# A change to a kernel

A Trainium2 kernel in Tile. Each change is traced through the code before it is run; then its result is given, and at the end why.

## The inputs

From the reference program:

~~~python
D_MODEL = 1024
BATCH = 1
SEQ = 128
DEPTH = 2
DEC_BATCH = 1
DEC_SEQ = 512
PAST_LEN = 256
GRID_W = 64
D_FF = 2816
N_MOD = 9
NORM_EPS = 1e-6
CHUNK = 128
D_SSM = 256
SSM_HEADS = 4
SSM_HEAD_DIM = 64
SSM_STATE = 128
SSM_GROUPS = 2
SSM_CONV = 3
SSM_CONV_CH = D_SSM + 2 * SSM_GROUPS * SSM_STATE
SSM_IN = D_SSM + SSM_CONV_CH + 2 * SSM_HEADS
D_HY = 256
HY_ORDER = 2
HY_CONV = 3
HY_BANDS = 16
HY_EMB = 1 + 2 * HY_BANDS
HY_HIDDEN = 64
HY_FAST_DECAY = 0.3
HY_SLOW_DECAY = 1.5
HY_TARGET = 1e-2
HY_IN = (HY_ORDER + 1) * D_HY
HY_FILT = 2 * HY_ORDER * D_HY
D_RET = 256
RET_HEADS = 4
RET_HEAD_DIM = 64
RET_IN = 4 * D_RET
ATT_HEADS = 4
ATT_KV_HEADS = 2
HEAD_DIM = 64
D_ATT = ATT_HEADS * HEAD_DIM
ATT_IN = D_ATT + 2 * ATT_KV_HEADS * HEAD_DIM
WINDOW = 128
ATT_BLOCK = 128
ROPE_BASE = 10000.0
D_MIX = D_SSM + D_HY + D_RET + D_ATT
D_IN = SSM_IN + HY_IN + RET_IN + ATT_IN
kernel_name = 'hybrid_ssd_hyena_retention_swa_prefix_trunk'
~~~

The reference program's inputs, by name, type and shape:

~~~text
x_prompt: float32 [1, 128, 1024]
x_sample: float32 [1, 512, 1024]
cache_k: float32 [1, 2, 256, 2, 64]
cache_v: float32 [1, 2, 256, 2, 64]
state_ssd: float32 [1, 2, 2, 4, 128, 64]
state_ret: float32 [1, 2, 2, 4, 64, 64]
c: float32 [1, 1024]
c_ctx: float32 [1024]
w_mod: float32 [2, 1024, 9216]
b_mod: float32 [2, 9216]
norm_w: float32 [2, 3, 1024]
ffn_w_in: float32 [2, 2, 1024, 5632]
ffn_w_out: float32 [2, 2, 2816, 1024]
mix_w_in: float32 [2, 1024, 3336]
mix_w_out: float32 [2, 1024, 1024]
ssd_conv_w: float32 [2, 3, 768]
ssd_conv_b: float32 [2, 768]
ssd_dt_bias: float32 [2, 2, 4]
ssd_a_log: float32 [2, 2, 4]
ssd_d: float32 [2, 4]
ssd_norm_w: float32 [2, 256]
hy_conv_w: float32 [2, 3, 768]
hy_conv_b: float32 [2, 768]
hy_w1: float32 [2, 33, 64]
hy_b1: float32 [2, 64]
hy_w2: float32 [2, 64, 64]
hy_b2: float32 [2, 64]
hy_w3: float32 [2, 64, 1024]
hy_freq: float32 [2, 64]
hy_bias: float32 [2, 2, 256]
ret_decay_logit: float32 [2, 2, 4]
ret_gn_w: float32 [2, 256]
attn_q_norm: float32 [2, 64]
attn_k_norm: float32 [2, 64]
attn_sink: float32 [2, 4]
~~~

## The kernel

This version passes the check below. Parts that the changes do not touch are left out, as marked.

~~~python
import math
from contextlib import ExitStack, contextmanager
import numpy as np
import concourse.bass as bass
import concourse.tile as tile
from concourse import mybir
from concourse.masks import make_identity
F32 = mybir.dt.float32
F32R = mybir.dt.float32r
AF = mybir.ActivationFunctionType
ALU = mybir.AluOpType
AX = mybir.AxisListType
PSUM = bass.MemoryType.PSUM
ADD, SUB, MUL, MAX, MIN, POW = ALU.add, ALU.subtract, ALU.mult, ALU.max, ALU.min, ALU.pow
NL = 2
EPS = 1e-6
NEG = -1.0e30
GCOLS = ((0, 128, 0), (128, 320, 1)), ((0, 320, 1),)
FFN_CHUNKS = (5, 5, 5, 4, 3), (4, 4, 4, 4, 3, 3)
KMAIN = 19
def coff(c):
    return 0 if c == 0 else 129 + 128 * (c - 1)
class PCols:
    def __init__(self):
        self.n = 0
        for name, w in (
            ("norm_w", 24), ("b_mod", 72), ("ssd_cw", 18), ("ssd_cb", 6), ("hy_cw", 18), ("hy_cb", 6),
            ("ssd_nw", 2), ("gn_w", 2), ("dt_bias", 1), ("hy_b1", 1), ("hy_b2", 1), ("hy_fr", 1),
            ("a_log", 8), ("d_skip", 4), ("sink", 4), ("dlog", 8), ("dlog2", 4),
        ):
            setattr(self, name, slice(self.n, self.n + w))
            self.n += w
PC = PCols()
_c1 = 6.28125
_c2 = math.floor((2.0 * math.pi - _c1) * 2.0**21) / 2.0**21
TWO_PI = (_c1, _c2, 2.0 * math.pi - _c1 - _c2)
class Trunk:
    def __init__(self, ctx, tc, I, O, tap=None):
        self.ctx, self.tc, self.nc, self.I, self.O = ctx, tc, tc.nc, I, O
        self.tap = tap or (lambda name, ap: None)
    def tt(self, out, a, b, op):
        self.nc.vector.tensor_tensor(out, a, b, op=op)
    def ts(self, out, a, s1, op0, s2=None, op1=None):
        if s2 is None:
            self.nc.vector.tensor_scalar(out, a, s1, None, op0=op0)
        else:
            self.nc.vector.tensor_scalar(out, a, s1, s2, op0=op0, op1=op1)
    def stt(self, out, a, s, b, op0, op1):
        self.nc.vector.scalar_tensor_tensor(out, a, s, b, op0=op0, op1=op1)
    def act(self, out, in_, f, **k):
        self.nc.scalar.activation(out, in_, f, **k)
    def acopy(self, out, in_):
        self.nc.scalar.copy(out, in_)
    def ccopy(self, out, in_):
        if CGACT:
            self.acopy(out, in_)
        else:
            self.nc.vector.tensor_copy(out, in_)
    def dma(self, out, in_):
        self.nc.sync.dma_start(out=out, in_=in_)
    def mm(self, out, lhsT, rhs, start=True, stop=True, **k):
        return self.nc.tensor.matmul(out, lhsT=lhsT, rhs=rhs, start=start, stop=stop, **k)
    def tr(self, out, in_):
        n = in_.shape[0]
        b = in_.base_partition()
        self.nc.tensor.transpose(out, in_, self.ident[b : b + n, b : b + n])
    def mx(self, *shape):
        t = self.mxp.tile([128, 512], F32, tag="mx", name="mx")
        return self.shaped(t, shape)
    @staticmethod
    def shaped(t, shape):
        n = int(np.prod(shape))
        t = t[:, :n]
        if len(shape) == 2:
            t = t.rearrange("p (a b) -> p a b", a=shape[0])
        elif len(shape) == 3:
            t = t.rearrange("p (a b c) -> p a b c", a=shape[0], b=shape[1])
        elif len(shape) == 4:
            t = t.rearrange("p (a b c d) -> p a b c d", a=shape[0], b=shape[1], c=shape[2])
        return t
    def small(self, shape, tag, bufs=2, dt=F32):
        return self.sp.tile(shape, dt, tag=tag, name=tag, bufs=bufs)
    def rsqrt(self, out, in_, scale):
        n = in_.shape[0]
        w = int(np.prod(in_.shape[1:]))
        v = self.small([128, 8], "rsq", bufs=4)
        self.ts(v[:n, :w], in_, scale, MUL, EPS, ADD)
        self.nc.gpsimd.tensor_tensor(out, v[:n, :w], self.mhalf[:n, :w], op=POW)
    def setup(self):
        tc, nc, ctx, I = self.tc, self.nc, self.ctx, self.I
        pool = lambda name, bufs=1, **k: ctx.enter_context(tc.tile_pool(name=name, bufs=bufs, **k))
# ... lines 92 to 99 left out
        self.ident = cp.tile([128, 128], F32, name="ident")
        make_identity(nc, self.ident)
        self.ones = cp.tile([128, 128], F32, name="ones")
        nc.gpsimd.memset(self.ones, 1.0)
        self.mhalf = cp.tile([128, 8], F32, name="mhalf")
        nc.gpsimd.memset(self.mhalf, -0.5)
        self.sel = cp.tile([128, 2], F32, name="sel")
        self.dma(self.sel, I["sel"])
        cond = cp.tile([128, 8, 2], F32, name="cond")
# ... lines 109 to 113 left out
        for li in range(NL):
            t = cp.tile([128, PC.n], F32, name=f"par{li}")
# ... lines 116 to 118 left out
        self.hw = [[cp.tile([128, 8, 322 if g == 0 else 320], F32R, name=f"h{p}{g}") for g in range(2)] for p in "hl"]
        self.hh, self.hl = ([[self.hw[p][g][:, m, 0:320] for g in range(2)] for m in range(8)] for p in range(2))
        self.mod = [cp.tile([128, 72, 2], F32, name=f"mod{li}") for li in range(NL)]
        self.sc = [cp.tile([128, 3, 8, 2], F32, name=f"sc{li}") for li in range(NL)]
        self.gate = [cp.tile([128, 3, 8, 2], F32, name=f"gate{li}") for li in range(NL)]
    def ring(self, name, n=640, dt=F32):
        return self.ringp.tile([128, n], dt, tag="ring", name=name)
    def xnew(self):
        t = [self.ring(f"x{m}") for m in range(8)]
        self.x = [[t[m][:, 320 * g : 320 * g + 320] for g in range(2)] for m in range(8)]
    def xload(self, src, behind=False):
        for g in range(2):
            for m in range(8):
                i = self.nc.sync.dma_start(out=self.x[m][g], in_=src[m, :, g * 320 : (g + 1) * 320])
                if behind:
                    self.tc.keep_in_program_order(i)
    def xspill(self, li, g):
        if g == 0:
            self.xd = self.drp.tile([8, 128, 640], F32, name=f"xd{li}")
        for m in range(8):
            self.dma(self.xd[m, :, g * 320 : (g + 1) * 320], self.x[m][g])
    def setup_mix(self, cp):
        I = self.I
        self.tri = cp.tile([128, 2, 128], F32, name="tri")
        self.dma(self.tri, I["tri"])
        self.amask = cp.tile([128, 640], F32, name="amask")
        self.dma(self.amask, I["amask"])
        self.rope = cp.tile([128, 2, 4, 64], F32, name="rope")
        self.dma(self.rope, I["rope"])
        self.lag = cp.tile([128, 2, 128], F32, name="lag")
        self.dma(self.lag, I["lag"])
        self.ramp = cp.tile([128, 4], F32, name="ramp")
        self.dma(self.ramp, I["ramp"])
    @contextmanager
    def tmp(self):
        with self.tc.tile_pool(name="tmp", bufs=2, side="right", reuse_waits="tile") as self.tp:
            yield
    def modulation_start(self, li, idx, pool, blocks=range(4)):
        pm = self.par[li]
        for cb in blocks:
            cb += 4 * idx
            ps = self.mx(256)
            for kh in range(2):
                raw = pool.tile([128, 1024], F32, tag="wms", name="wms", bufs=WMS)
# ... lines 163 to 166 left out
            row = pool.tile([128, 256], F32, tag="modrow", name="modrow", bufs=2)
# ... lines 168 to 174 left out
    def mod_finish(self, li, idx, first, count):
        pm = self.par[li]
        m = self.mod[li][:, 8 * idx + first : 8 * idx + first + count, :]
        n, what = divmod(idx, 3)
        if what == 1:
            nw = pm[:, PC.norm_w][:, 8 * n + first : 8 * n + first + count].unsqueeze(2).to_broadcast([128, count, 2])
            self.stt(self.sc[li][:, n, first : first + count], m, 1.0, nw, ADD, MUL)
        elif what == 2:
            self.ts(self.gate[li][:, n, first : first + count], m, 1.0 if n == 1 else 0.5, MUL)
    def condb_start(self, pool):
        cb = pool.tile([128, 2, 1024], F32, name="condb", bufs=1)
        for j in range(4):
            row = self.ring("condrow")[:1, :512]
            self.dma(row, self.I["condr"][j : j + 1])
            ps = self.mx(512)
            self.mm(ps, self.ones[0:1, :], row)
            self.act(cb[:, j // 2, 512 * (j % 2) : 512 * (j % 2) + 512], ps, AF.Silu)
        return cb
    def modulation(self, todo, pool, tiles=range(8), bufs=2, pin=False, cb=None):
        nc = self.nc
        if cb is None:
            cb = pool.tile([128, 2, 1024], F32, name="condb", bufs=1)
            self.dma(cb, self.I["condb"])
            self.act(cb, cb, AF.Silu)
        for li, idx in todo:
            for mt in tiles:
                mt += 8 * idx
                raw = pool.tile([128, 1024], F32, tag="wm", name="wm", bufs=bufs)
                self.dma(raw, self.I["wmodT"][li, mt])
                for st in range(2):
                    junk = pool.tile([128, 1024], mybir.dt.bfloat16, tag="wmj", name="wmj", bufs=1)
                    i = self.modpiece(junk, raw, cb[:, st], self.mod[li][:, mt, st : st + 1])
                    if pin:
                        self.tc.keep_in_program_order(i)
                        if st == 0:
                            yield
                self.tt(self.mod[li][:, mt], self.mod[li][:, mt],
                        self.par[li][:, PC.b_mod][:, mt : mt + 1].to_broadcast([128, 2]), ADD)
                if idx % 3 == 1:
                    self.mod_finish(li, idx, mt - 8 * idx, 1)
                elif mt == 8 * idx + 7:
                    self.mod_finish(li, idx, 0, 8)
                yield
    def modpiece(self, junk, raw, cb, out):
        return self.nc.vector.tensor_tensor_reduce(junk, raw, cb, 1.0, 0.0, op0=MUL, op1=ADD, accum_out=out)
    def square(self, m, g, adder=None):
        if m == 0 and g not in self.ssum:
            self.ssum[g] = self.tp.tile([128, 320], F32, tag="nsum", name="nsum", bufs=2), set()
        s, seen = self.ssum[g]
        if m in seen:
            return
        seen.add(m)
        if m == 0:
            self.act(s, self.x[m][g], AF.Square)
        else:
            sq = self.tp.tile([128, 320], F32, tag="nt", name="nsq", bufs=2)
            self.act(sq, self.x[m][g], AF.Square)
            (adder or (self.nc.vector if g and m > 5 else self.nc.gpsimd)).tensor_tensor(s, s, sq, op=ADD)
    def norm_stats(self, g, adder, pin):
# ... lines 234 to 243 left out
        dg = self.tp.tile([128, 320], F32, tag="nt", name="ndg", bufs=2)[:64].rearrange("p (a b) -> p a b", a=5)
# ... lines 245 to 248 left out
        return pb
    def shifts(self, li, n):
        sh = self.mod[li][:, 24 * n : 24 * n + 8, :]
        self.acopy(self.hw[0][0][:, :, 320:322], sh)
        self.tt(self.hw[1][0][:, :, 320:322], sh, self.hw[0][0][:, :, 320:322].bitcast(F32), SUB)
    def norm(self, li, n, g, adder=None, pin=False):
        pb = self.norm_stats(g, adder or self.nc.gpsimd, pin)
        yield
        for m in range(0, 8, 2):
            t = self.ring("nx").rearrange("p (a b) -> p a b", a=2)
            for i in range(2):
                for a, b, st in GCOLS[g]:
                    self.stt(t[:, i, a:b], self.x[m + i][g][:, a:b], self.sc[li][:, n, m + i, st : st + 1], pb[:, a:b], MUL, MUL)
            hi = self.hw[0][g][:, m : m + 2, 0:320]
            self.acopy(hi, t)
            self.tt(self.hw[1][g][:, m : m + 2, 0:320], t, hi.bitcast(F32), SUB)
    def norm7(self, li, n, g):
        pb = self.norm_stats(g, self.nc.gpsimd, False)
        yield
        self.V[g] = []
        for m in range(0, 8, 2):
            t = self.ring("nv").rearrange("p (a b) -> p a b", a=2)
            for i in range(2):
                for a, b, st in GCOLS[g]:
                    self.stt(t[:, i, a:b], self.x[m + i][g][:, a:b], self.sc[li][:, n, m + i, st : st + 1], pb[:, a:b], MUL, MUL)
                    self.act(t[:, i, a:b], t[:, i, a:b], AF.Identity, bias=self.mod[li][:, 24 * n + m + i, st : st + 1])
            self.split(self.hw[0][g][:, m : m + 2, 0:320], self.hw[1][g][:, m : m + 2, 0:320], t)
            self.V[g].append(t)
    def sums(self, j):
        b11, b21, b12, b22 = (self.V[g][j + 2 * i] for g in range(2) for i in range(2))
        T = lambda p, i: self.T[p][:, 2 * j : 2 * j + 2, i]
        self.tt(b11, b12, b11, SUB)
        self.tt(b12, b12, b22, SUB)
        self.split(T(0, 0), T(1, 0), b12)
        self.tt(b22, b22, b11, SUB)
        self.split(T(0, 1), T(1, 1), b22)
        self.tt(b21, b21, b22, SUB)
        self.split(T(0, 2), T(1, 2), b21)
    def split(self, hi, lo, t):
        self.acopy(hi, t)
        self.tt(lo, t, hi.bitcast(F32), SUB)
    def rawload(self, src, n):
        raw = self.wp.tile([128, 1024], F32, tag="raw", name="raw", bufs=RB)[:, :n]
        self.dma(raw, src)
        return raw
    def wload(self, src, n):
        return self.wsplit(self.rawload(src, n))
    def wsplit(self, t):
        n = int(np.prod(t.shape[1:]))
        hi = self.wp.tile([128, 1024], F32R, tag="hi", name="hi", bufs=WB)[:, :n]
        lo = self.wp.tile([128, 1024], F32R, tag="lo", name="lo", bufs=WB)[:, :n]
        self.acopy(hi, t)
        self.tt(lo, t, hi.bitcast(F32), SUB)
        return hi, lo
    def mm3(self, ps, parts):
        last = len(parts) - 1
        for k, (wh, wl, h, l) in enumerate(parts):
            self.mm(ps, wh, h, start=k == 0, stop=False)
            self.mm(ps, wh, l, start=False, stop=False)
            self.mm(ps, wl, h, start=False, stop=k == last)
    def unit(self, w, g, M=128, shifts=True):
        n = 322 if shifts and g == 0 else 320
        ps = self.mmp.tile([128, 512], F32, tag="mm", name="mm")[:M, :n]
        hi, lo = w
        self.mm3(ps, [(hi[:, k * M : (k + 1) * M], lo[:, k * M : (k + 1) * M],
                       self.hw[0][g][:, k, :n], self.hw[1][g][:, k, :n]) for k in range(8)])
        return ps
    def factor(self, which):
        if which in ("B11", "B21", "B22", "T1"):
            o, g = {"B11": (0, 0), "B21": (4, 0), "T1": (0, 1), "B22": (4, 1)}[which]
            return [(self.hh[j + o][g], self.hl[j + o][g]) for j in range(4)]
        return [[self.T[p][:, j, ("T3", "T2", "T4").index(which)] for p in range(2)] for j in range(4)]
    def product(self, ps, w, half, which, first, last):
        for j, (h, l) in enumerate(self.factor(which)):
            c = slice(512 * half + 128 * j, 512 * half + 128 * j + 128)
            k = {} if first else {"skip_group_check": True}
            self.mm(ps, w[0][:, c], h, start=first and j == 0, stop=False, **k)
            self.mm(ps, w[0][:, c], l, start=False, stop=False, **k)
            self.mm(ps, w[1][:, c], h, start=False, stop=j == 3, **k)
    def accumulate(self, li, n, m, g, ps):
        for a, b, st in GCOLS[g]:
            xs = self.x[m][g][:, a:b]
            self.stt(xs, ps[:, a:b], self.gate[li][:, n, m, st : st + 1], xs, MUL, ADD)
    def ffn(self, li, w, todo, rate, after_group, ahead=()):
        I, n = self.I, 2 * w
        ff = 0
        with self.tc.tile_pool(name="ffn", bufs=2, side="right", reuse_waits="tile") as mp, self.tmp(), \
                self.tc.tile_pool(name="mods", bufs=1, side="right", reuse_waits="tile") as modp:
            mods = self.modulation(todo, modp, bufs=MBUF, pin=PIN) if todo else iter(())
            credit = 0.0
            for ci, nk in enumerate(FFN_CHUNKS[0]):
                G = []
                for f in range(ff, ff + nk):
                    wg, wu = (ahead[i] if 2 * f + i < len(ahead) else self.wload(I["ffnin"][li, w, 2 * f + i], 1024)
                              for i in range(2))
                    gh = self.ring("gh", 640, F32R)
                    gl = self.ring("gl", 640, F32R)
                    for g in range(2):
                        c = slice(320 * g, 320 * g + 320)
                        pg = self.unit(wg, g)
                        if g == 0:
                            cg = mp.tile([128, 2, 2], F32, tag="cg", name="cg", bufs=3)
                            self.ccopy(cg[:, 0], pg[:, 320:322])
                        t = mp.tile([128, 320], F32, tag="sg", name="sg", bufs=3)
# ... lines 353 to 357 left out
                        p = mp.tile([128, 320], F32, tag="gu", name="gu")
# ... lines 359 to 361 left out
                        self.tt(gl[:, c], p, gh[:, c].bitcast(F32), SUB)
                        credit += 2.0 if ci == 0 else rate
                        while credit >= 1.0:
                            next(mods, None)
                            credit -= 1.0
                    G.append([(gh[:, 320 * g : 320 * g + 320], gl[:, 320 * g : 320 * g + 320]) for g in range(2)])
                if ci == len(FFN_CHUNKS[0]) - 1:
                    for _ in mods:
                        pass
                if ci < len(FFN_CHUNKS[0]) - 1:
                    for m in range(8):
                        hi, lo = self.wload(I["ffnoutA"][li, w, m, :, ff * 128 : (ff + nk) * 128], nk * 128)
                        for g in range(2):
                            ps = self.mmp.tile([128, 512], F32, tag="mm", name="mm")[:, :320]
                            self.mm3(ps, [(hi[:, k * 128 : (k + 1) * 128], lo[:, k * 128 : (k + 1) * 128]) + G[k][g]
                                          for k in range(nk)])
                            self.accumulate(li, n, m, g, ps)
                        next(mods, None)
                else:
                    ws = [self.wload(I["ffnoutB"][li, w, b], 1024) for b in range(3)]
                    for g in range(2):
                        for m in range(8):
                            if g and m == NPOS:
                                next(done, None)
                            ps = self.mmp.tile([128, 512], F32, tag="mm", name="mm")[:, :320]
                            parts = []
                            for k in range(nk):
                                b, j = divmod(m * nk + k, 8)
                                parts.append((ws[b][0][:, j * 128 : (j + 1) * 128],
                                              ws[b][1][:, j * 128 : (j + 1) * 128]) + G[k][g])
# ... lines 392 to 394 left out
                        if g:
                            next(done, None)
                        done = after_group(g)
                        next(done, None)
                    next(done, None)
                ff += nk
    def quad(self, li, w, f, sp, mp, halves):
        nc = self.nc
        gate, up = (self.rawload(self.I["ffnin"][li, w, 2 * f + i], 1024) for i in range(2))
        a11, a12, a21, a22 = gate[:, :512], gate[:, 512:], up[:, :512], up[:, 512:]
        sa = sp.tile([128, 2, 512], F32, tag="sa", name="sa", bufs=1)
        sb = sp.tile([128, 2, 512], F32, tag="sb", name="sb", bufs=SB)
        add = self.tt
        ab = self.wsplit(gate)
        add(sa[:, 0], a21, a11, SUB)
        add(sb[:, 0], a21, a22, ADD)
        add(sa[:, 1], sb[:, 0], a11, SUB)
        add(sb[:, 1], a12, sa[:, 1], SUB)
        new = lambda pool, tag, name: pool.tile([128, 512], F32, tag=tag, name=name)[:, :320]
        A, B, C = new(self.mmp, "mm", "mm"), new(self.mxp, "mx", "mb"), new(self.mxp, "mx", "mc")
        sg = mp.tile([128, 640], F32, tag="sg", name="sg", bufs=2)
        def copied(ps, name):
            t = mp.tile([128, 320], F32, tag="cp", name=name, bufs=CB)
            self.acopy(t, ps)
            return t
        self.product(B, ab, 1, "B21", True, True)
        self.product(A, ab, 0, "B11", True, False)
        p1 = copied(A, "p1")
        self.tt(sg[:, :320], B, p1, ADD)
        self.act(sg[:, :320], sg[:, :320], AF.Silu)
        wa = self.wsplit(sa.rearrange("p a b -> p (a b)"))
        self.product(C, wa, 0, "T3", True, False)
        p7 = copied(C, "p7")
        yield
        w4 = self.wsplit(a22)
        self.product(A, wa, 1, "T2", False, False)
        q = copied(A, "q")
        self.product(C, w4, 0, "T4", False, True)
        self.tt(q, C, q, ADD)
        self.tt(sg[:, :320], q, sg[:, :320], MUL)
        gh = self.ring("gh", 640, F32R)
        gl = self.ring("gl", 640, F32R)
        if halves:
            self.split(gh[:, :320], gl[:, :320], sg[:, :320])
        yield
        wb = self.wsplit(sb.rearrange("p a b -> p (a b)"))
        self.product(A, wb, 0, "T1", False, False)
        self.tt(p7, A, p7, ADD)
        yield
        self.product(A, wb, 1, "B22", False, True)
        self.act(sg[:, 320:], A, AF.Silu)
        self.tt(sg[:, 320:], p7, sg[:, 320:], MUL)
        o = 320 if halves else 0
        self.split(gh[:, o:], gl[:, o:], sg[:, o:])
        self.G.append([(gh[:, 320 * g : 320 * g + 320], gl[:, 320 * g : 320 * g + 320]) for g in range(2)])
    def ffn7(self, li, w, todo, rate, after_group):
        I, n = self.I, 2 * w
        pool = lambda name: self.tc.tile_pool(name=name, bufs=2, side="right", reuse_waits="tile")
        with pool("ws") as sp, pool("ffn") as mp, pool("mods") as modp, self.tmp():
            mods = self.modulation(todo, modp, bufs=MBUF, pin=PIN) if todo else iter(())
            credit = 0.0
            self.G = []
            def finish(q):
                for _ in q:
                    pass
            def down(ff, nk):
                G, self.G = self.G[:nk], self.G[nk:]
                for m in range(8):
                    hi, lo = self.wload(I["ffnoutA"][li, w, m, :, ff * 128 : (ff + nk) * 128], nk * 128)
                    for g in range(2):
                        ps = self.mmp.tile([128, 512], F32, tag="mm", name="mm")[:, :320]
                        self.mm3(ps, [(hi[:, k * 128 : (k + 1) * 128], lo[:, k * 128 : (k + 1) * 128]) + G[k][g]
                                      for k in range(nk)])
                        self.accumulate(li, n, m, g, ps)
                    next(mods, None)
            def direct(f):
                ws = [self.wload(I["ffnin"][li, w, 2 * f + i], 1024) for i in range(2)]
                sg = mp.tile([128, 640], F32, tag="sg", name="sg", bufs=2)
                gh = self.ring("gh", 640, F32R)
                gl = self.ring("gl", 640, F32R)
                for g in range(2):
                    c = slice(320 * g, 320 * g + 320)
                    self.act(sg[:, c], self.unit(ws[0], g, shifts=False), AF.Silu)
                    self.tt(sg[:, c], self.unit(ws[1], g, shifts=False), sg[:, c], MUL)
                    self.split(gh[:, c], gl[:, c], sg[:, c])
                self.G.append([(gh[:, 320 * g : 320 * g + 320], gl[:, 320 * g : 320 * g + 320]) for g in range(2)])
            for f in range(NDIR):
# ... lines 482 to 484 left out
            for j in range(2):
                self.split(self.hw[0][1][:, 2 * j : 2 * j + 2, 0:320], self.hw[1][1][:, 2 * j : 2 * j + 2, 0:320], self.V[0][j])
            ends = [sum(FFN_CHUNKS[1][: i + 1]) for i in range(len(FFN_CHUNKS[1]))]
            prev = None
            for f in range(NDIR, 22):
                q = self.quad(li, w, f, sp, mp, f == 21)
                next(q)
                if prev is not None:
                    next(prev)
                next(q)
                if prev is not None:
                    finish(prev)
                    if f in ends:
                        ci = ends.index(f)
                        down(f - FFN_CHUNKS[1][ci], FFN_CHUNKS[1][ci])
                prev = q
                credit += rate
                while credit >= 1.0:
                    next(mods, None)
                    credit -= 1.0
            finish(prev)
            for _ in mods:
                pass
            nk = FFN_CHUNKS[1][-1]
            ws = [self.wload(I["ffnoutB"][li, w, b], 1024) for b in range(3)]
            G = self.G
            for g in range(2):
                for m in range(8):
                    if g and m == NPOS:
                        next(done, None)
                    ps = self.mmp.tile([128, 512], F32, tag="mm", name="mm")[:, :320]
                    parts = []
                    for k in range(nk):
                        b, j = divmod(m * nk + k, 8)
                        parts.append((ws[b][0][:, j * 128 : (j + 1) * 128],
                                      ws[b][1][:, j * 128 : (j + 1) * 128]) + G[k][g])
                    self.mm3(ps, parts)
                    self.accumulate(li, n, m, g, ps)
                    if li + 1 < NL:
                        self.square(m, g)
                if g:
                    next(done, None)
                done = after_group(g)
                next(done, None)
            next(done, None)
    def sin(self, pool, a, ps, b, fr):
        n, L = a.shape
        k = pool.tile([64, 512], F32, tag="sk", name="sk")[:, :L]
        self.ts(a, ps, b, ADD, fr, MUL)
        magic = 12582912.0
        self.ts(k, a, 1.0 / (2.0 * math.pi), MUL, magic, ADD)
        self.ts(k, k, magic, SUB)
        for c in TWO_PI:
            self.stt(a, k, -c, a, MUL, ADD)
        self.ts(a, a, 3.1415925, MIN, -3.1415925, MAX)
        self.act(a, a, AF.Sin)
    def load_tables(self, pool, names=("fe", "fo", "ie")):
        I = self.I
        t = {}
        for n in names:
            t[n] = pool.tile([128, 2, 2, 256], F32, name=f"tab_{n}")
            self.dma(t[n], I["tab_" + n])
        n = 4 if "ie" in names else 2
        t["c"] = pool.tile([128, n, 128], F32, name="tab_c")
        self.dma(t["c"], I["tab_c"][:, :n])
        return t
    def filters(self, layers):
        nc, I = self.nc, self.I
        out = {}
        with self.tc.tile_pool(name="filt", bufs=1, reuse_waits="tile") as p:
            feats = p.tile([33, 640], F32, name="feats")
            self.dma(feats, I["feats"])
            W1, W2 = {}, {}
            for li in layers:
                W1[li] = p.tile([33, 64], F32, name="w1")
                self.dma(W1[li], I["hy_w1"][li])
                W2[li] = p.tile([64, 64], F32, name="w2")
                self.dma(W2[li], I["hy_w2"][li])
            tab = self.load_tables(p, ("fe", "fo"))
            win = p.tile([128, 5, 256], F32, name="win")
            self.dma(win, I["win"])
            for li in layers:
                pm = self.par[li]
                ks = self.drp.tile([2, 2, 128, 2, 2, 2, 128], F32, name=f"kern_s{li}")
                kc = self.drp.tile([2, 128, 2, 256], F32, name=f"kern_c{li}")
                out[li] = ks, kc
                b1, b2, fr = (pm[:64, s] for s in (PC.hy_b1, PC.hy_b2, PC.hy_fr))
                for L, f0 in ((512, 128), (128, 0)):
                    ps = self.mx(L)
                    self.mm(ps[:64], W1[li], feats[:, f0 : f0 + L])
                    h1 = p.tile([65, 512], F32, tag="h", name="h1", bufs=2)[:, :L]
# ... lines 576 to 578 left out
                    h2 = p.tile([65, 512], F32, tag="h", name="h2", bufs=2)[:, :L]
# ... lines 580 to 583 left out
                    for o in range(2):
                        w3 = p.tile([65, 512], F32, tag="w3", name="w3", bufs=1)
                        self.dma(w3, I["hy_w3"][li, o])
                        S = [p.tile([128, 4, 256], F32, tag=f"pm{j}", name=f"pm{j}")[:, :nt] for j in range(2)]
                        for t in range(nt):
# ... lines 589 to 595 left out
                            hw = p.tile([128, 2, 256], F32, tag="hw", name="hw", bufs=1)
# ... lines 597 to 602 left out
                        if L == 512:
                            for c in range(2):
                                for kt in range(2):
                                    kout = p.tile([128, 2, 256], F32, tag="kout", name="kout")
# ... lines 607 to 611 left out
                                    ev = p.tile([128, 256], F32, tag="kev", name="kev", bufs=1)
# ... lines 613 to 620 left out
                        else:
# ... lines 622 to 624 left out
                            kco = p.tile([128, 2, 256], F32, tag="kout", name="kco")
# ... lines 626 to 628 left out
    def evacuate(self, ps, g, out, cg, func=AF.Identity):
        if g == 0:
            self.ccopy(cg, ps[:, 320:322])
        for a, b, st in GCOLS[g]:
            self.act(out(320 * g + a, 320 * g + b), ps[:, a:b], func, bias=cg[:, st : st + 1])
    def mix_unit(self, li, i, func=AF.Identity):
        w = self.wload(self.I["mixin"][li, i], 1024)
        u = self.ring(f"u{i}", 644)
        cg = self.small([128, 2], "ucg", 4)
        for g in range(2):
            self.evacuate(self.unit(w, g), g, lambda a, b: u[:, a:b], cg, func)
        return u
    def conv_unit(self, li, i, cw, cb, ncw, silu):
        pm = self.par[li]
        w = self.wload(self.I["mixin"][li, i], 1024)
        pad = self.ring("pad", 644)
        for z in (0, 129, 642):
            self.nc.gpsimd.memset(pad[:, z : z + 1], 0.0)
        cg = self.small([128, 2], "ucg", 4)
        for g in range(2):
            self.evacuate(self.unit(w, g), g, lambda a, b: pad[:, a + 1 + (a >= 128) : b + 1 + (a >= 128)], cg)
        W = lambda k: pm[:, cw][:, 3 * ncw + k : 3 * ncw + k + 1]
        u = self.ring(f"u{i}", 644)
        o = u[:, 0:641]
        if ncw < CACT[silu]:
            self.act(o, pad[:, 1:642], AF.Identity, scale=W(1), bias=pm[:, cb][:, ncw : ncw + 1])
        else:
            self.ts(o, pad[:, 1:642], W(1), MUL, pm[:, cb][:, ncw : ncw + 1], ADD)
        self.stt(o, pad[:, 0:641], W(0), o, MUL, ADD)
        self.stt(o, pad[:, 2:643], W(2), o, MUL, ADD)
        if silu:
            self.act(o, o, AF.Silu)
        return u
    def hyena(self, li, U, ks, kc):
        nc = self.nc
        Y = U[2]
        with self.tc.tile_pool(name="hy", bufs=1, side=SIDES["hy"], reuse_waits="tile") as p:
            tab = self.load_tables(p)
            for o in range(2):
# ... lines 668 to 670 left out
                vt = p.tile([128, 256], F32, tag="cvt", name="cvt")
                self.acopy(vt, pt.rearrange("p a b -> p (a b)"))
                kk = p.tile([128, 2, 256], F32, tag="V0", name="ckk")
# ... lines 674 to 677 left out
                y = p.tile([128, 2, 256], F32, tag="A", name="cy")
                t = p.tile([128, 2, 256], F32, tag="B", name="ct")
# ... lines 680 to 691 left out
            for o in range(2):
                for h in range(2):
# ... lines 694 to 698 left out
                    vt = p.tile([128, 4, 128], F32, tag="vt", name="vt", bufs=2)
                    self.acopy(vt, pt)
                    K = p.tile([128, 2, 2, 2, 128], F32, tag="K", name="K", bufs=1)
                    self.dma(K, ks[o, h])
                    V = []
                    for c in range(2):
# ... lines 705 to 710 left out
                        ev = p.tile([128, 2, 128], F32, tag="ev", name="ev", bufs=2)
                        self.acopy(ev, pf[:, 0])
                        v = p.tile([128, 2, 2, 128], F32, tag=f"V{c}", name=f"V{c}", bufs=1)
# ... lines 714 to 719 left out
                    a = p.tile([128, 2, 2, 128], F32, tag="A", name="A", bufs=1)
                    b = p.tile([128, 2, 2, 128], F32, tag="B", name="B", bufs=1)
# ... lines 722 to 754 left out
    def ssd(self, li, UZ, UX, UB, UC, dtw):
        nc, I, O, pm = self.nc, self.I, self.O, self.par[li]
        Y = UZ
        with self.tc.tile_pool(name="ssd", bufs=1, side=SIDES["ssd"], reuse_waits="tile") as p:
            sm = lambda shape, name, bufs=1: p.tile(shape, F32, tag=name, name=name, bufs=bufs)
# ... lines 760 to 791 left out
            cd = self.drp.tile([5, 8 * 128], F32, name=f"cumd{li}")
# ... lines 793 to 798 left out
            INC = []
# ... lines 800 to 834 left out
            def out1(c):
# ... lines 836 to 839 left out
                EE = []
                for d in range(2):
                    E = sm([128, 4, 128], "E", 4)
# ... lines 843 to 853 left out
                M = EE[0]
# ... lines 855 to 889 left out
            def out2(c, y, rr):
                self.ts(y, y, rr, MUL)
                pt = self.mx(2, 128)
                for h in range(2):
                    self.tr(pt[:, h], y[:, 128 * h : 128 * h + 128])
                for h in range(2):
                    self.act(Y[h][:, 128 * c : 128 * c + 128], pt[:, h], AF.Copy, scale=pm[:, PC.ssd_nw][:, h : h + 1])
# ... lines 897 to 903 left out
    def retention(self, li, UQ, UK, UV, UG):
        nc, I, O, pm = self.nc, self.I, self.O, self.par[li]
        Y = UG
        with self.tc.tile_pool(name="ret", bufs=1, side=SIDES["ret"], reuse_waits="tile") as p:
            sm = lambda shape, name, bufs=1: p.tile(shape, F32, tag=name, name=name, bufs=bufs)
# ... lines 909 to 911 left out
            D = sm([128, 4, 128], "D")
# ... lines 913 to 929 left out
            KV, INC = [], []
# ... lines 931 to 960 left out
            def out1(c):
                o = 128 * c
                M = sm([128, 2, 2, 128], "M", 2)
# ... lines 964 to 1000 left out
            def out2(c, y, rr):
                o = 128 * c
                self.tt(y, y, rr.unsqueeze(2).to_broadcast([128, 4, 64]), MUL)
                pt = self.mx(2, 128)
                yf = y.rearrange("p h q -> p (h q)")
                for h in range(2):
                    self.tr(pt[:, h], yf[:, 128 * h : 128 * h + 128])
                for h in range(2):
                    self.stt(Y[h][:, o : o + 128], pt[:, h], pm[:, PC.gn_w][:, h : h + 1], UG[h][:, o : o + 128], MUL, MUL)
# ... lines 1010 to 1016 left out
    def attention(self, li, UQ, UK, UV):
        nc, I, O, pm = self.nc, self.I, self.O, self.par[li]
        Y = UQ
        with self.tc.tile_pool(name="att", bufs=1, side=SIDES["att"], reuse_waits="tile") as p:
            sm = lambda shape, name, bufs=1: p.tile(shape, F32, tag=name, name=name, bufs=bufs)
# ... lines 1022 to 1114 left out
            def values(c, sc, sums, blocks):
# ... lines 1116 to 1119 left out
                for h in range(4):
# ... lines 1121 to 1126 left out
                    if h % 2:
                        self.acopy(pT[:, 0:n1], p1)
                    else:
                        nc.vector.tensor_copy(pT[:, 0:n1], p1)
                    if nb > 4:
                        p2 = self.mx(128)
                        b = blocks[4][0]
                        self.tr(p2, sc[h][:, 128 * b : 128 * b + 128])
                        self.acopy(pT[:, 4], p2)
                    for i, (_, src) in enumerate(blocks):
                        v = UV[:, 128 * src : 128 * src + 128] if src >= 0 else cv[:, -1 - src]
                        self.mm(po[:, h], pT[:, i], v[:, 64 * kv : 64 * kv + 64], start=i == 0, stop=i == nb - 1)
# ... lines 1139 to 1159 left out
    def mix(self, li, kern, after_group):
        with self.tc.tile_pool(name="mixc", bufs=1, side="left", reuse_waits="tile") as p:
            self.setup_mix(p)
            Y = self.mixers(li, kern)
        with ExitStack() as ctx:
            self.fac = ctx
            ctx.enter_context(self.factors())
            self.mix_out(li, Y, after_group)
            self.fac = ctx.pop_all()
    def mixers(self, li, kern):
        I = self.I
        if FPOS[li] == 2:
            kern.update(self.filters([li]))
        hy = [[self.conv_unit(li, 2 * j + h, PC.hy_cw, PC.hy_cb, 2 * j + h, False) for h in range(2)] for j in range(3)]
        if FPOS[li] == 3:
            kern.update(self.filters([li]))
        YH = self.hyena(li, hy, *kern[li])
        Y = list(YH)
        for name in ORDER:
            if name == "ssd":
                UZ = [self.mix_unit(li, 6 + h, AF.Silu) for h in range(2)]
                sc = [self.conv_unit(li, 8 + j, PC.ssd_cw, PC.ssd_cb, j, True) for j in range(6)]
                w = self.wload(I["mixdt"][li], 64)
                dtw = []
                cg = self.small([128, 2], "ucg", 4)[:8]
                for g in range(2):
                    d = self.ring("dtw")[:8]
                    self.evacuate(self.unit(w, g, M=8), g, lambda a, b: d[:, a - 320 * g : b - 320 * g], cg)
                    dtw.append(d[:, :320])
                y = self.ssd(li, UZ, sc[0:2], sc[2:4], sc[4:6], dtw)
            elif name == "ret":
                ur = [self.mix_unit(li, 14 + j, AF.Silu if j >= 6 else AF.Identity) for j in range(8)]
                y = self.retention(li, ur[0:2], ur[2:4], ur[4:6], ur[6:8])
            else:
                ua = [self.mix_unit(li, 22 + j) for j in range(4)]
                y = self.attention(li, ua[0:2], ua[2], ua[3])
            for h in range(2):
                self.tap(f"y{name}_{li}_{h}", y[h][:, 0:640])
            Y += y
        return Y
    def mix_out(self, li, Y, after_group):
        I = self.I
        def split(k):
            off = 1 if k < 2 else 0
            for g in range(2):
                for a, b, st in GCOLS[g]:
                    o = 320 * g + a + (off if st else 0)
                    src = Y[k][:, o : o + b - a]
                    self.acopy(self.hh[k][g][:, a:b], src)
                    self.tt(self.hl[k][g][:, a:b], src, self.hh[k][g][:, a:b].bitcast(F32), SUB)
        self.xnew()
        self.xload(self.xd, XB)
        for part, ks in enumerate(MPARTS[:-1]):
            for k in ks:
                split(k)
            nk = len(ks)
            per = max(1, 8 // nk)
            for b in range(8 // per):
                hi, lo = self.wload(I[f"mixout{part}"][li, b], per * nk * 128)
                for m in range(per):
                    for g in range(2):
                        ps = self.mmp.tile([128, 512], F32, tag="mm", name="mm")[:, :320]
# ... lines 1222 to 1226 left out
        with self.tmp():
            ws = [self.wload(I[f"mixout{len(MPARTS) - 1}"][li, b], 1024) for b in range(2)]
            for g in range(2):
                for m in range(8):
                    if g and m == NPOS:
                        next(done, None)
                    ps = self.mmp.tile([128, 512], F32, tag="mm", name="mm")[:, :320]
                    parts = []
# ... lines 1235 to 1241 left out
                if g:
                    next(done, None)
                done = after_group(g)
                next(done, None)
            next(done, None)
    @contextmanager
    def factors(self):
        with self.tc.tile_pool(name="fac", bufs=1, side="left", reuse_waits="tile") as p:
            self.T = [p.tile([128, 4, 3, 320], F32R, name=f"t{q}") for q in "hl"]
            yield
    def store(self, g):
        for m in range(8):
            self.dma(self.O["yT"][m, :, g * 320 : (g + 1) * 320], self.x[m][g])
    def run(self):
        self.setup()
        with self.tc.tile_pool(name="start", bufs=2, side="right", reuse_waits="tile") as p, self.tmp():
            nc = self.nc
            cb = self.condb_start(p)
            self.xload(self.I["xT"])
            norms = [self.norm(0, 0, g, nc.vector, True) for g in range(2)]
            scale = self.modulation([(0, 1)], p, tiles=range(4, 8), bufs=SMB, cb=cb)
            shift = self.modulation([(0, 0)], p, tiles=range(2 * SPE, 8), bufs=SMB, cb=cb)
            for j in range(2 + SPE):
                self.modulation_start(0, 1 if j < 2 else 0, p, range(j % 2, j % 2 + 1) if j < 4 else range(j - 2, j - 1))
                for gen in (scale, scale) if j < 2 else (shift,):
                    next(gen, None)
                for g in range(2):
                    if j == SORD[g] or j == SORD[2 + g]:
                        next(norms[g], None)
            for _ in shift:
                pass
            self.shifts(0, 0)
            ahead = [self.wload(self.I["ffnin"][0, 0, i], 1024) for i in range(2)]
            for n in norms:
                next(n, None)
        kern = self.filters([0]) if FPOS[0] == 0 else {}
        todo = [[(0, i) for i in range(2, 9)] + [(1, 0)], [(1, 1)],
                [(1, i) for i in range(2, 9)], []]
        for li in range(NL):
            def n1(g):
                if g == 0:
                    self.shifts(li, 1)
                yield from self.norm(li, 1, g)
                self.xspill(li, g)
            def n2(g):
                yield from self.norm7(li, 2, g)
            def n3(g):
                if li + 1 < NL:
                    if g == 0:
                        self.shifts(li + 1, 0)
                    yield from self.norm(li + 1, 0, g)
                else:
                    self.store(g)
                    yield
            if li and FPOS[1] == 0:
                kern.update(self.filters([li]))
            self.ffn(li, 0, todo[2 * li], RATES[2 * li], n1, () if li else ahead)
            for m in range(8):
                for g in range(2):
                    self.tap(f"x1_{li}_{m}_{g}", self.x[m][g])
            self.mix(li, kern, n2)
            for m in range(8):
                for g in range(2):
                    self.tap(f"x2_{li}_{m}_{g}", self.x[m][g])
            self.ffn7(li, 1, todo[2 * li + 1], RATES[2 * li + 1], n3)
            self.fac.close()
ORDER = ("ssd", "att", "ret")
SIDES = {"hy": "left", "ssd": "right", "ret": "left", "att": "right"}
XB = False
MPARTS = (0, 1, 2, 3, 4, 5), (6, 7)
FPOS = (0, 0)
ALAG = 2
RLAG = 1
SLAG = 1
SB = 2
NDIR = 2
CB = 3
CGACT = True
MBUF = 2
NPOS = 8
RATES = 2.3, 1.0, 1.9, 1.0
PIN = True
WB = 3
EACT = 1
RB = 3
WMS = 6
SMB = 4
SPE = 4
CACT = 0, 0
SORD = 0, 0, 2, 9
SCB = 8
NB = 20
def prepare(inp):
# ... lines 1335 to 1363 left out
    w = a["mix_w_out"][:, rows, :].reshape(NL, 8, 128, 8, 128)
    for part, ks in enumerate(MPARTS):
        n = len(ks) * max(1, 8 // len(ks))
        v = w[:, list(ks)].transpose(0, 3, 1, 2, 4).reshape(NL, -1, n, 128, 128)
        r[f"mixout{part}"] = c(v.transpose(0, 1, 3, 2, 4).reshape(NL, -1, 128, n * 128))
# ... lines 1369 to 1452 left out
OUTS = {
# ... lines 1454 to 1456 left out
def build(tc, I, O, tap=None):
    with ExitStack() as ctx:
        Trunk(ctx, tc, I, O, tap).run()
def kernel(**inputs):
# ... lines 1461 to 1464 left out
    I = {k: nc.dram_tensor(f"in_{k}", v.shape, mybir.dt.from_np(v.dtype), kind="ExternalInput").ap()
         for k, v in arrays.items()}
    O = {k: nc.dram_tensor(f"out_{k}", s, F32, kind="ExternalOutput").ap() for k, s in OUTS.items()}
# ... lines 1468 to 1476 left out
~~~

## The check

Each version is built for the chip and then run in the instruction-level simulator with its race detector on. The run must end, and the outputs must be finite and agree with the reference within bounds. A version can fail by a data race, a semaphore race, a deadlock, NaN or inf, wrong values, a read of memory that it has not written, or a refusal by the build. The simulator fills memory that was never written with NaN and refuses most reads of bytes that still belong to an earlier tile. Tile gives a tile its slot at its first write; tiles of one tag take their slots in the order in which the code first writes them, while other ready work may be reordered; a deadlock over slots is found when the kernel is built.

## Change 1, to the kernel above

~~~diff
--- before.py
+++ after.py
@@ -16,7 +16,7 @@
 EPS = 1e-6
 NEG = -1.0e30
 GCOLS = ((0, 128, 0), (128, 320, 1)), ((0, 320, 1),)
-FFN_CHUNKS = (5, 5, 5, 4, 3), (4, 4, 4, 4, 3, 3)
+FFN_CHUNKS = 5, 5, 5, 4, 3
 KMAIN = 19
 def coff(c):
     return 0 if c == 0 else 129 + 128 * (c - 1)
@@ -336,7 +336,7 @@
                 self.tc.tile_pool(name="mods", bufs=1, side="right", reuse_waits="tile") as modp:
             mods = self.modulation(todo, modp, bufs=MBUF, pin=PIN) if todo else iter(())
             credit = 0.0
-            for ci, nk in enumerate(FFN_CHUNKS[0]):
+            for ci, nk in enumerate(FFN_CHUNKS):
                 G = []
                 for f in range(ff, ff + nk):
                     wg, wu = (ahead[i] if 2 * f + i < len(ahead) else self.wload(I["ffnin"][li, w, 2 * f + i], 1024)
@@ -365,10 +365,10 @@
                             next(mods, None)
                             credit -= 1.0
                     G.append([(gh[:, 320 * g : 320 * g + 320], gl[:, 320 * g : 320 * g + 320]) for g in range(2)])
-                if ci == len(FFN_CHUNKS[0]) - 1:
+                if ci == len(FFN_CHUNKS) - 1:
                     for _ in mods:
                         pass
-                if ci < len(FFN_CHUNKS[0]) - 1:
+                if ci < len(FFN_CHUNKS) - 1:
                     for m in range(8):
                         hi, lo = self.wload(I["ffnoutA"][li, w, m, :, ff * 128 : (ff + nk) * 128], nk * 128)
                         for g in range(2):
@@ -447,13 +447,18 @@
         o = 320 if halves else 0
         self.split(gh[:, o:], gl[:, o:], sg[:, o:])
         self.G.append([(gh[:, 320 * g : 320 * g + 320], gl[:, 320 * g : 320 * g + 320]) for g in range(2)])
-    def ffn7(self, li, w, todo, rate, after_group):
+    def ffn7(self, li, w, todo, ndir, rates, after_group):
         I, n = self.I, 2 * w
         pool = lambda name: self.tc.tile_pool(name=name, bufs=2, side="right", reuse_waits="tile")
         with pool("ws") as sp, pool("ffn") as mp, pool("mods") as modp, self.tmp():
             mods = self.modulation(todo, modp, bufs=MBUF, pin=PIN) if todo else iter(())
-            credit = 0.0
             self.G = []
+            credit = [0.0]
+            def some(rate):
+                credit[0] += rate
+                while credit[0] >= 1.0:
+                    next(mods, None)
+                    credit[0] -= 1.0
             def finish(q):
                 for _ in q:
                     pass
@@ -466,7 +471,7 @@
                         self.mm3(ps, [(hi[:, k * 128 : (k + 1) * 128], lo[:, k * 128 : (k + 1) * 128]) + G[k][g]
                                       for k in range(nk)])
                         self.accumulate(li, n, m, g, ps)
-                    next(mods, None)
+                    some(rates[1])
             def direct(f):
                 ws = [self.wload(I["ffnin"][li, w, 2 * f + i], 1024) for i in range(2)]
                 sg = mp.tile([128, 640], F32, tag="sg", name="sg", bufs=2)
@@ -477,16 +482,20 @@
                     self.act(sg[:, c], self.unit(ws[0], g, shifts=False), AF.Silu)
                     self.tt(sg[:, c], self.unit(ws[1], g, shifts=False), sg[:, c], MUL)
                     self.split(gh[:, c], gl[:, c], sg[:, c])
+                    some(rates[0])
                 self.G.append([(gh[:, 320 * g : 320 * g + 320], gl[:, 320 * g : 320 * g + 320]) for g in range(2)])
-            for f in range(NDIR):
+            ends = [sum(FFN_CHUNKS[: i + 1]) for i in range(len(FFN_CHUNKS))]
+            for f in range(ndir):
                 direct(f)
                 if f < 2:
                     self.sums(f)
+                if f + 1 in ends:
+                    nk = FFN_CHUNKS[ends.index(f + 1)]
+                    down(f + 1 - nk, nk)
             for j in range(2):
                 self.split(self.hw[0][1][:, 2 * j : 2 * j + 2, 0:320], self.hw[1][1][:, 2 * j : 2 * j + 2, 0:320], self.V[0][j])
-            ends = [sum(FFN_CHUNKS[1][: i + 1]) for i in range(len(FFN_CHUNKS[1]))]
             prev = None
-            for f in range(NDIR, 22):
+            for f in range(ndir, 22):
                 q = self.quad(li, w, f, sp, mp, f == 21)
                 next(q)
                 if prev is not None:
@@ -496,16 +505,13 @@
                     finish(prev)
                     if f in ends:
                         ci = ends.index(f)
-                        down(f - FFN_CHUNKS[1][ci], FFN_CHUNKS[1][ci])
+                        down(f - FFN_CHUNKS[ci], FFN_CHUNKS[ci])
                 prev = q
-                credit += rate
-                while credit >= 1.0:
-                    next(mods, None)
-                    credit -= 1.0
+                some(rates[2])
             finish(prev)
             for _ in mods:
                 pass
-            nk = FFN_CHUNKS[1][-1]
+            nk = FFN_CHUNKS[-1]
             ws = [self.wload(I["ffnoutB"][li, w, b], 1024) for b in range(3)]
             G = self.G
             for g in range(2):
@@ -520,7 +526,7 @@
                                       ws[b][1][:, j * 128 : (j + 1) * 128]) + G[k][g])
                     self.mm3(ps, parts)
                     self.accumulate(li, n, m, g, ps)
-                    if li + 1 < NL:
+                    if li + 1 < NL or w == 0:
                         self.square(m, g)
                 if g:
                     next(done, None)
@@ -1168,11 +1174,7 @@
             self.fac = ctx.pop_all()
     def mixers(self, li, kern):
         I = self.I
-        if FPOS[li] == 2:
-            kern.update(self.filters([li]))
         hy = [[self.conv_unit(li, 2 * j + h, PC.hy_cw, PC.hy_cb, 2 * j + h, False) for h in range(2)] for j in range(3)]
-        if FPOS[li] == 3:
-            kern.update(self.filters([li]))
         YH = self.hyena(li, hy, *kern[li])
         Y = list(YH)
         for name in ORDER:
@@ -1274,9 +1276,9 @@
             ahead = [self.wload(self.I["ffnin"][0, 0, i], 1024) for i in range(2)]
             for n in norms:
                 next(n, None)
-        kern = self.filters([0]) if FPOS[0] == 0 else {}
-        todo = [[(0, i) for i in range(2, 9)] + [(1, 0)], [(1, 1)],
-                [(1, i) for i in range(2, 9)], []]
+        kern = self.filters(range(NL))
+        todo = [[(0, i) for i in range(2, 9)], [(1, 0), (1, 1)],
+                [(1, i) for i in range(2, 8)], [(1, 8)]]
         for li in range(NL):
             def n1(g):
                 if g == 0:
@@ -1287,15 +1289,15 @@
                 yield from self.norm7(li, 2, g)
             def n3(g):
                 if li + 1 < NL:
-                    if g == 0:
-                        self.shifts(li + 1, 0)
-                    yield from self.norm(li + 1, 0, g)
+                    yield from self.norm7(li + 1, 0, g)
                 else:
                     self.store(g)
                     yield
-            if li and FPOS[1] == 0:
-                kern.update(self.filters([li]))
-            self.ffn(li, 0, todo[2 * li], RATES[2 * li], n1, () if li else ahead)
+            if li == 0:
+                self.ffn(li, 0, todo[0], RATES[0], n1, ahead)
+            else:
+                self.ffn7(li, 0, todo[2], NDIR[1], RATES[2], n1)
+                self.fac.close()
             for m in range(8):
                 for g in range(2):
                     self.tap(f"x1_{li}_{m}_{g}", self.x[m][g])
@@ -1303,23 +1305,22 @@
             for m in range(8):
                 for g in range(2):
                     self.tap(f"x2_{li}_{m}_{g}", self.x[m][g])
-            self.ffn7(li, 1, todo[2 * li + 1], RATES[2 * li + 1], n3)
-            self.fac.close()
+            self.ffn7(li, 1, todo[2 * li + 1], NDIR[2 * li], RATES[2 * li + 1], n3)
+        self.fac.close()
 ORDER = ("ssd", "att", "ret")
 SIDES = {"hy": "left", "ssd": "right", "ret": "left", "att": "right"}
 XB = False
 MPARTS = (0, 1, 2, 3, 4, 5), (6, 7)
-FPOS = (0, 0)
 ALAG = 2
 RLAG = 1
 SLAG = 1
 SB = 2
-NDIR = 2
+NDIR = 2, 12, 2
 CB = 3
 CGACT = True
 MBUF = 2
 NPOS = 8
-RATES = 2.3, 1.0, 1.9, 1.0
+RATES = 2.0, (1.5, 1.0, 0.5), (2.2, 1.0, 1.0), (2.0, 1.0, 3.0)
 PIN = True
 WB = 3
 EACT = 1
~~~

### Trace

1. The hunks in order.
 - `FFN_CHUNKS` becomes one tuple, `5, 5, 5, 4, 3`; `ffn` drops its `[0]`.
 - `ffn7` takes `ndir, rates`. `some(rate)` advances the modulation generator in `down`, in `direct` and in the quad loop.
 - The direct loop may now call `down`; the split of `V[0]` follows all `ndir` direct blocks. Ring tiles `gh`, `gl` and `nv` are touched.
 - `square` also runs for `w == 0`.
 - `mixers` loses its filter calls. `run` calls `filters(range(NL))` once, touching tags in pool `filt` and DRAM tiles `kern_s*`, `kern_c*`.
 - `todo` is redistributed. `n3` uses `norm7`. Layer 1's first FFN becomes `ffn7` with `NDIR[1]` = 12.
 - `self.fac.close()` moves: once after that FFN, once after the loop.
 - `NDIR` becomes a tuple, three entries of `RATES` become tuples and `FPOS` disappears.

2. Chunk bookkeeping: does each `down` find the right `G`? `ends` = 5, 10, 15, 19, 22.
 - With `ndir` = 2, the quad loop at f=5 has run `finish(prev)` for 4, so `G` holds 0..4 and `down(0, 5)` takes all five. At f=10 it holds 5..9, at 15 it holds 10..14, at 19 it holds 15..18. The tail holds 19, 20, 21.
 - With `ndir` = 12, f=4 calls `down(0, 5)` and f=9 calls `down(5, 5)`. Blocks 10 and 11 stay, quads 12, 13, 14 join, and f=15 calls `down(10, 5)`.
 - The main part is 19 and the tail 3, matching `KMAIN` and the three `ffnoutB` tiles of 8 blocks (8*3 = 24). The old second tuple also had 19 + 3, so the offsets `ff * 128` keep their meaning.

3. Are the weights of one f valid for both direct and quad use? `direct` reads `hi[:, k*128:(k+1)*128]` for k 0..7 of gate and up. `quad` takes `gate[:, :512]` as k 0..3 and `gate[:, 512:]` as k 4..7, likewise `up`. One layout serves both, so moving the border to 12 does not demand another host layout. `prepare` is largely left out.

4. Layer 1's gate for n=0 is `gate[1][:, 0]`, written by `mod_finish` for idx 2. Is it written before `down(0, 5)` reads it?
 - `todo[2]` begins with (1, 2). With `PIN` each of its 8 tiles yields twice, so `mod_finish` runs during the 16th `next`.
 - Each direct block calls `some(2.2)` twice. Five blocks give 10 calls and 22.0 credits, at least 21 advances even with rounding. 21 > 16, so the gate is written first.

5. The same question for (1, 8), now in the last `ffn7`. `direct(0)` and `direct(1)` give 4 × 2.0 = 8 advances. The quad iterations f=2, 3, 4 each end in `some(3.0)`, giving 9 more. That is 17 before the `down` in iteration f=5, and the 16th writes the gate. The margin is one, and these rates are exact in floating point.

6. The other modulation values.
 - Layer 0: `todo[0]` holds idx 2..8. In `ffn`, chunk 0 gives 2.0 × 10 = 20 advances, above 16, before the first accumulate. All are drained before `n1`; idx 8 serves its `ffn7`.
 - `todo[1]` holds (1, 0) and (1, 1). `for _ in mods: pass` completes both before `n3` runs `norm7(1, 0, g)`, which reads `sc[1][:, 0]` and `mod[1][:, m]`.
 - `todo[2]` drains idx 3..7 before layer 1's `n1`, `mix` and `n2`.

7. `n3` no longer calls `shifts(li + 1, 0)`. Does anything read columns 320:322 in layer 1's first FFN? `direct` uses `unit(..., shifts=False)`, hence 320 columns, and `norm7` adds the shift through `AF.Identity` with a bias. `n1` calls `shifts(1, 1)` before `mix` reads 322 columns. Closed.

8. Ring slots, with `x` live in 8 tiles. `NB = 20` looks like the pool size, but the pool line is left out.
 - On entry to layer 1's first FFN: x 8 + V 8 = 16. `direct(0)` adds 2, making 18. `sums(0)` then ends the use of `V[0][2]`, `V[1][0]`, `V[1][2]`; `sums(1)` ends that of `V[0][3]`, `V[1][1]`, `V[1][3]`.
 - `V[0][0]` and `V[0][1]` are read by the split after the direct loop, so they stay through f=11.
 - At f=4: x 8 + V 2 + G 10 = 20. All slots are taken, none is missing.
 - At f=5 `gh` needs a slot; `down(0, 5)` stands before it and needs no ring tile, so it drains and frees ten. No cycle at 20 slots; 19 would lock.

9. Ring slots in the quad form with chunks of five. A quad calls `self.ring("gh")` in its second stage but first writes it in the last split, unless f == 21. Quad 5 therefore first writes after `down(0, 5)`: x 8 + G 10 = 18. At f=21 the early split meets x 8 + G for 19 and 20 (4) + 2 = 14.
 - In `n3`, `V[0]` is written when G's last readers have been issued: 8 + 6 + 4 = 18. `V[1]` comes later and the six G slots free without it.

10. `self.T` lifetime. The `fac` pool opened in layer 0's `mix` stays open through layer 0's `ffn7` and layer 1's first `ffn7`, whose `sums` rewrites T. The tracked dependencies order that rewrite after the earlier quads' reads. `self.fac.close()` follows, and layer 1's `mix` opens a new pool after its `mixc` closes. No two are open together.

11. The split of `V[0][j]` over `hw[0][1][:, 0:4]` happens after all 12 direct blocks, whose `unit` reads the original `hw`. The quads want T1 there and the original `B22` in rows 4..7, which stay untouched. The values are right.

12. `square` for `w == 0` in layer 1: `n1` there uses `norm`, whose statistics need all eight squares. `square` needs `self.tp`, opened by `self.tmp()` in `ffn7`. In the last FFN no squares start and `n3` only stores. `norm_stats` is partly left out.

13. `filters([0, 1])`: `W1[li]` and `W2[li]` use the same names for both layers in a pool of `bufs=1`. Can this lock?
 - If they share a slot, the load of `W1[1]` waits until layer 0's last matmul on `W1[0]`, for L=128.
 - On a strictly code-ordered sync queue, `load_tables` and `win` would sit behind it, and layer 0 needs them: a cycle.
 - However, other ready work may be reordered. The table, window and `w3` loads are of other tags and ready, so they can go ahead; layer 0 completes, then `W1[1]` loads. No true dependency leads from layer 0 to `W1[1]`. It holds by the scheduler's freedom, so some risk remains.
 - `kern_s{li}` and `kern_c{li}` have separate names, and layer 1's filters survive in DRAM until its `hyena`.

14. Space. Layer 1's first `ffn7` opens the same pools beside `fac` as layer 0's `ffn7`, where `todo` already filled `mods`: condb 8192 + wm 2 × 4096 + wmj 2048 bytes. The last `ffn7` now gets those tiles too, the same footprint. A second `w1`/`w2` pair would add 512 bytes.

15. Weighing. No certain fault appears. The riskiest new access is `gh`/`gl` of block 4 in layer 1's first FFN, with all 20 ring slots in use; step 8's sum and the `down` that precedes block 5 close it. Next are the one-advance margin of the last gate, closed by 17 ≥ 16, and the shared `w1` name. The forecast is a pass, with a slot deadlock as the main alternative.

Verdict before the run: it passes the check (chance of passing: 79 in 100).

### Result

The version passed the check. It also gave the right result on a Trainium2 chip.

## Why change 1 passed

A near version read memory that it had not written, or went out of bounds:

~~~text
RuntimeError: Attempt to read data for sbuf tensor gate1_112 (id: 31) accessed memory that's uninitialized
~~~

From that version to this one:

~~~diff
--- before.py
+++ after.py
@@ -1321,5 +1321,5 @@
 MBUF = 2
 NPOS = 8
-RATES = 2.0, (1.5, 1.0, 0.5), (2.2, 1.0, 1.0), (1.7, 1.0, 0.0)
+RATES = 2.0, (1.5, 1.0, 0.5), (2.2, 1.0, 1.0), (2.0, 1.0, 3.0)
 PIN = True
 WB = 3
~~~

The easiest place to break is the last `ffn7`. The change moves `(1, 8)`, which writes `gate[1][:, 2]`, from layer 1's first FFN, where `for _ in mods: pass` finished it early, into `todo[3]`. Now `down` may read that gate in `accumulate` while the generator is still running; its drain comes only after the quad loop.

With `PIN` set, `(1, 8)` needs 16 advances: 8 tiles, two yields each. `mod_finish` writes the gate in the 16th. The first `down` stands in quad iteration f=5. Before it, two direct blocks call `some(2.0)` four times, giving 8, and iterations 2, 3 and 4 call `some(3.0)`, giving 9. The total is 17, so the gate is written first. The line that keeps it right is `RATES`, with last entry `(2.0, 1.0, 3.0)`.

The near version had `(1.7, 1.0, 0.0)`: 4 × 1.7 = 6.8, so 6 advances, and nothing from the quads. The first `accumulate` then read `gate1` unwritten, as the message says of `gate1_112`; the exact slice is inferred. The order comes from the code: a read traced before its write has no producer to wait for. The message confirms the missing write.

The trace in hindsight. Step 5 decided it: 8 + 9 = 17 against 16, with its margin of one, recounts correctly, and the near version broke exactly there. Step 4's 22.0 credits and step 6's 20 advances also recount.

Step 9 is false in "the early split meets x 8 + G for 19 and 20 (4) + 2 = 14". At f=21 `next(q)` runs before `finish(prev)`, so block 20 is not yet written: 8 + 2 + 2 = 12, and 14 only afterwards.

Step 8 took `NB` as the ring size, and step 13 guessed at shared `w1` slots; those pool and scheduling details are not printed. Step 12 rested partly on `norm_stats`, left out. The pass settles that neither the ring nor the two-layer `filters` locks here. That 19 slots would lock is not run.

To carry over. When a change moves a value's producer into a rate-driven generator that runs alongside its consumer, count the advances up to the first read in code order and compare them with the advance that writes the value; a drain after that read does not help.
